# A change to a kernel

A Trainium2 kernel in raw Bass. Each change is traced through the code before it is run; then its result is given, and at the end why.

## The inputs

From the reference program:

~~~python
D_MODEL = 1024
BATCH = 1
SEQ = 512
DEPTH = 1
POOL_WINDOWS = (2, 4, 8, 16)
POOL_GROUPS = 4
POOL_GROUP_DIM = 128
POOL_WIDTH = POOL_GROUPS * POOL_GROUP_DIM
ATTN_HEADS = 8
ATTN_HEAD_DIM = 128
ATTN_WIDTH = ATTN_HEADS * ATTN_HEAD_DIM
KV_DIM = ATTN_HEAD_DIM
IDX_HEADS = 4
IDX_DIM = 64
TOPK_MAX = 256
Q_BLOCK = 128
N_BUCKETS = 32
MAX_DISTANCE = 128
N_MEM = 256
MEM_HEADS = 4
MEM_HEAD_DIM = 128
MEM_WIDTH = MEM_HEADS * MEM_HEAD_DIM
D_FF = -(-8 * D_MODEL // (3 * 256)) * 256
EPS = 1e-6
IN_SPLITS = (POOL_WIDTH, ATTN_WIDTH, KV_DIM, KV_DIM, IDX_HEADS * IDX_DIM, IDX_DIM, IDX_HEADS, D_MODEL, D_MODEL)
IN_WIDTH = sum(IN_SPLITS)
DEPTH_2 = 2
HEAD_DIM = 64
ATTN_WIDTH_2 = D_MODEL
N_Q_HEADS = ATTN_WIDTH_2 // HEAD_DIM
N_KV_HEADS = N_Q_HEADS // 4
Q_PER_KV = N_Q_HEADS // N_KV_HEADS
KV_WIDTH = N_KV_HEADS * HEAD_DIM
WINDOW = 128
ATTN_BLOCK = 128
D_INNER = D_MODEL
SSM_HEAD_DIM = 64
N_SSM_HEADS = D_INNER // SSM_HEAD_DIM
N_SSM_GROUPS = 2
D_STATE = 128
def setup_inputs(seed=0):
    out = dict(first_inputs(seed))
    for name, value in second_inputs(seed + 1).items():
        if name != "x":
            out[name + "_2"] = value
    return out
def setup_inputs(seed=0):
    import zlib
    import numpy as np
    out = dict(_drawn_inputs(seed))
    spreads = {}
    factors = {'norm_mix_post': 3.158,
     'pool_scale': 2.955,
     'norm_mem_pre': 3.69,
     'norm_mem_post': 3.562,
     'norm_ffn_pre': 3.335,
     'norm_ffn_post': 4.828,
     'conv_b_2': 7.653,
     'd_skip_2': 3.964,
     'ssm_norm_w_2': 24.552,
     'sinks_2': 4.912}
    for name, (base, spread) in spreads.items():
        noise = np.random.default_rng([zlib.crc32(name.encode()), seed]).standard_normal(out[name].shape)
        drawn = base * np.exp(spread * noise) if base else spread * noise
        out[name] = __import__('jax').numpy.asarray(drawn.astype(out[name].dtype))
    for name, factor in factors.items():
        out[name] = (out[name] * factor).astype(out[name].dtype)
    return out
~~~

## The kernel

This version passes the check below. Parts that the changes do not touch are left out, as marked.

~~~python
from contextlib import ExitStack
import numpy as np
import concourse.bass as bass
from concourse import mybir
F32 = mybir.dt.float32
F32R = mybir.dt.float32r
I32 = mybir.dt.int32
ALU = mybir.AluOpType
ACT = mybir.ActivationFunctionType
AX = mybir.AxisListType.X
P = 128
T = 512
NT = T // P
D = 1024
KD = D // P
BLOCKS = 8
RING = 4
KB = 1024
EPS1 = 1e-6
EPS2 = 1e-5
NEG = -1e30
TAKEN = -3e38
TOPK = 128
ALPHA = 4.0 ** 0.25
POOL_WINDOWS = (2, 4, 8, 16)
D_FF = 2816
KF = D_FF // P
NM = 256
WARM = 4
C_ID, C_ONE, C_CAUS, C_TRIL, C_DIST, C_HOT, C_INV, C_SLOPE = 0, 128, 256, 384, 512, 896, 1280, 1344
C_N = 1360
(Q_MIXPRE, Q_MIXPOST, Q_MEMPRE, Q_MEMKV, Q_MEMPOST, Q_FFNPRE, Q_FFNPOST, Q_PSCALE, Q_TAB) = \
    (0, 8, 16, 24, 32, 40, 48, 56, 60)
Q_N = 68
L_CW, L_CB, L_SKIP, L_NORM, L_LNG, L_LNB, L_SINK, L_DTB, L_ALOG, L_N = 0, 48, 60, 68, 76, 84, 92, 108, 109, 110
class Signal:
    def __init__(self, sem, step=1):
        self.sem, self.step, self.n, self.at = sem, step, 0, {}
    def add(self, *key):
        self.n += self.step
        assert self.at.setdefault(key, self.n) == self.n, key
        return self.sem, self.step
    def __call__(self, *key):
        return self.sem, self.at.get(key, 1)
class Counting:
    def nothing(self, *a, **k):
        return self
    matmul = transpose = activation = tensor_tensor = tensor_scalar = scalar_tensor_tensor = nothing
    tensor_copy = tensor_reduce = tensor_tensor_scan = reciprocal = max = match_replace = memset = nothing
    dma_start = wait_ge = then_inc = nothing
DMA_SIGNALS = ("par", "con", "lpar", "mem", "strip", "stored_rows", *(f"x{k}" for k in range(KD)),
# ... lines 52 to 58 stand in the diff
    "lo", "summed", "scaled", "step", "indexed", "chosen", "masked", "evened", "moved", "gated", "updated",
    "convolved", "decay", "chunked", "merged",
)
class Memory:
    def __init__(self, nc, ctx, ins, out):
        base = (nc.sbuf_base + 63) // 64 * 64
        def at(name, kb, shape, dt=F32):
            size = 4 * int(np.prod(shape[1:]))
            assert base + kb * KB + size <= nc.sbuf_top, (name, kb, size)
            return nc.alloc_sbuf_tensor_at(name, shape, dt, offset=base + int(kb * KB))
        self.ins, self.out = ins, out
        self.bank, self.unit = {}, {}
        self.X = at("X", 0, [P, KD, T])
        self.RAW = at("RAW", 16, [P, RING, BLOCKS * P])
        self.WH = at("WH", 32, [P, RING, BLOCKS * P], F32R)
        self.WL = at("WL", 48, [P, RING, BLOCKS * P], F32R)
        self.AH = at("AH", 64, [P, KD, T], F32R)
        self.AL = at("AL", 80, [P, KD, T], F32R)
        self.SUMS = at("SUMS", 111.5 + 92.5, [P, T])
        self.SQ = at("SQ", 96, [P, 2, T])
        self.RSTD = at("RSTD", 100, [P, 2, T])
        self.CON = at("CON", 104, [P, C_N])
        self.PAR = at("PAR", 109.375, [P, Q_N])
        self.LPARS = at("LPARS", 109.75, [P, 2, L_N])
        self.SINKB = at("SINKB", 110.6875, [P, 2, 16])
        self.ST = at("ST", 111.125, [P, 64])
        self.ONES = at("ONES", 111.375, [P, 8])
        Z = 111.5
        self.IDENT = self.CON[:, C_ID:C_ID + P]
        self.ONEC = self.CON[:, C_ONE:C_ONE + 1]
        self.psum = [ctx.enter_context(nc.psum_tensor(f"bank{b}", [P, T], F32)) for b in range(8)]
        self.kT = at("kT", Z + 0, [P, T])
        self.vTM = at("vTM", Z + 2, [P, NT, P])
        self.MSK = at("MSK", Z + 4, [P, 1280])
        self.STRIP = at("STRIP", Z + 9, [P, 8, 256])
# ... lines 94 to 156 left out
def over(t, n, w):
    return t.unsqueeze(2).to_broadcast([P, n, w])
# ... lines 159 to 162 left out
def sync_program(e, m, s, n_units):
    for u in range(n_units):
# ... lines 165 to 167 left out
        if u < RING:
            for k in ((1,), (2, 3), (4, 5), (6, 7))[u]:
                e.dma_start(m.X[:, k, :], m.ins["x"][:, k, :]).then_inc(*s[f"x{k}"].add())
# ... lines 171 to 173 left out
    for k in range(KD):
        e.wait_ge(*s["copied"]("ln", 1, k))
        e.dma_start(m.out[:, k, :], m.X[:, k, :]).then_inc(*s["stored"].add(k))
    e.wait_ge(*s["stored"](KD - 1))
def gpsimd_program(e, m, s, n_units):
    e.memset(m.UP[:, 0, 0:T], 0.0).then_inc(*s["zeros"].add())
    e.memset(m.ONES[:, :], 1.0).then_inc(*s["ones"].add())
    e.wait_ge(*s["rowed"]())
    e.dma_start(m.ins["scratch"], m.ROW[0:8, :].unsqueeze(1).to_broadcast([8, P, 384])).then_inc(*s["stored_rows"].add())
    for u in range(m.unit.get(("mixed", 3), 0) + 2, m.unit.get(("a", KD - 1), 0) + 1 + 1):
        e.wait_ge(*s["unit_hi"](u))
        e.tensor_tensor(m.WL[:, u % RING, :], m.RAW[:, u % RING, :], m.WH[:, u % RING, :].bitcast(F32), ALU.subtract).then_inc(
            *s["unit_low"].add(u))
    e.wait_ge(*s["stored_rows"]())
    e.dma_start(m.STRIP[:, :, :], m.ins["scratch"].rearrange("h p c -> h (p c)")[:, 127:127 + P * 383]
                .rearrange("h (p c) -> p h c", c=383)[:, :, 0:256]).then_inc(*s["strip"].add())
    for L in range(2):
        e.wait_ge(*s["decay"](L))
        e.dma_start(m.ins["decays"][L], m.acF[0:16, :]).then_inc(*s["rates"].add(L))
        e.wait_ge(*s["rates"](L))
        def decays(c, g):
            if c or g:
                e.wait_ge(*s["exped"]("decays", L, c if g else c - 1, 1 - g))
            e.dma_start(m.A[:, :, :], m.ins["decays"][L, 8 * g:8 * g + 8, c * P:(c + 1) * P].partition_broadcast(P)).then_inc(
                *s["rates_spread"].add(L, c, g))
        def weights(c, t):
            e.wait_ge(*s["moved"]("winweight", L, c, t))
            e.dma_start(m.ins["weights"][L, c, t].rearrange("h q p -> (h q) p"), m.WROW[t][:, :]).then_inc(
                *s["weights"].add(L, c, t))
            e.wait_ge(*s["weights"](L, c, t))
            if c:
                e.wait_ge(*s["evened"]("win", L, c - 1, t))
            elif t:
                e.wait_ge(*s["turned"]("dt", L))
            for hh in range(2):
                i = e.dma_start(m.WSP[t][64 * hh:64 * hh + 64, :],
                                m.ins["weights"][L, c, t, hh].rearrange("q p -> (q p)").partition_broadcast(64))
                i.then_inc(*s["weights_spread"].add(L, c, t, hh))
        decays(0, 0)
        for c in range(NT):
            decays(c, 1)
            weights(c, 0)
# ... lines 216 to 221 stand in the diff
    place = {"block": 0, "tile": 0}
    A_hi, A_lo = (lambda k: m.AH[:, k, :]), (lambda k: m.AL[:, k, :])
    def free(b):
        if b in emptied:
            e.wait_ge(*emptied[b])
    def product(o, hi, lo, nk, key, ks=None, cols=P, more=False, need=None, parts="hl"):
        for k in ks or range(nk):
            u, b = divmod(place["block"], BLOCKS)
            if b == 0 and "h" in parts:
                e.wait_ge(*split(m, s, u))
            if need:
                need(k)
            wh, wl = (t[:, u % RING, b * P:b * P + cols] for t in (m.WH, m.WL))
            if "h" in parts:
                w = e.matmul(o, wh, hi(k), start=k == 0, stop=False, skip_group_check=True)
                if b == 0 and u:
                    w.then_inc(*s["unit_read"].add(u - 1))
                w = e.matmul(o, wl, hi(k), start=False, stop=False, skip_group_check=True)
            if "l" in parts:
                w = e.matmul(o, wh, lo(k), start=False, stop=k == nk - 1, skip_group_check=True)
                if k == nk - 1:
                    w.then_inc(*s["tile"].add(*key))
                    m.unit[key] = u
            done = b == BLOCKS - 1 or (k == nk - 1 and not more)
            place["block"] = (u + 1) * BLOCKS if done else place["block"] + 1
    def next_bank():
        place["tile"] += 1
        return place["tile"] % 2
    def dense(hi, lo, nk, key, reader, n=T, **how):
        b = m.bank[key] = next_bank()
        free(b)
        product(psum[b][0:how.get("cols", P), 0:n], hi, lo, nk, key, **how)
        emptied[b] = s[reader](*key)
    def group(hi, lo, nk, keys, reader, stage, between=None, before=None):
        m.bank.update((key, 2 + i) for i, key in enumerate(keys))
        for k in range(nk):
# ... lines 258 to 261 left out
            for i, key in enumerate(keys):
                if k == 0:
                    free(2 + i)
# ... lines 265 to 271 left out
        for i, key in enumerate(keys):
            emptied[2 + i] = s[reader](*key)
    def mm(o, l, r, start, stop):
        return e.matmul(o, l, r, start=start, stop=stop, skip_group_check=True)
    def turn(o, a):
        k = a.shape[0]
        return e.transpose(o, a, m.IDENT[0:k, 0:k])
    def keep_at_work(n):
        free(5)
        for i in range(n):
            mm(psum[5][:, 0:256], m.IDENT, m.CON[:, 0:256], True, True)
    def total(key, n=KD, nt=NT):
        e.wait_ge(*s["summed"](key, n - 2))
        free(7)
        for q in range(nt):
            mm(psum[7][:, q:q + 1], m.SUMS[:, q * P:(q + 1) * P], m.ONEC, q == 0, False)
        e.wait_ge(*s["squared"](key, n - 1))
        for q in range(nt):
            w = mm(psum[7][:, q:q + 1], m.SQ[:, (n - 1) % 2, q * P:(q + 1) * P], m.ONEC, False, True)
        w.then_inc(*s["total"].add(key))
        emptied[7] = s["step"](key, "v")
    def spread(key, slot, c=None, nt=NT):
        c = 36 + 8 * slot if c is None else c
        e.wait_ge(*s["step"](key, "root"))
        free(6)
        for q in range(nt):
            w = mm(psum[6][:, q * P:(q + 1) * P], m.ST[:, c + q:c + q + 1].to_broadcast([P, P]), m.IDENT, q == 0, True)
        w.then_inc(*s["spread"].add(key))
        emptied[6] = s["updated"]("x", key, KD - 1) if key in ("out", "memout", "down") else s["rstd"](key)
    def shifted_total(L, k):
        e.wait_ge(*s["updated"]("z", L, k))
        first = k == KD - 2
        if first:
            free(6)
        for q in range(NT):
            w = mm(psum[6][:, q:q + 1], m.X[:, k, q * P:(q + 1) * P], m.ONEC, first and q == 0, not first)
        if first:
            e.wait_ge(*s["summed"](("ln", L), k))
            free(7)
            src = m.SUMS
        else:
            w.then_inc(*s["total"].add("rest", L))
            emptied[6] = s["step"](("ln", L), "rest")
            e.wait_ge(*s["squared"](("ln", L), k))
            src = m.SQ[:, k % 2, :]
        for q in range(NT):
            w = mm(psum[7][:, q:q + 1], src[:, q * P:(q + 1) * P], m.ONEC, first and q == 0, not first)
# ... lines 319 to 332 stand in the diff
    def mix_total():
        e.wait_ge(*s["con"]())
        total("mix")
    group(A_hi, A_lo, KD, [("ki",), ("qi", 0), ("qi", 1), ("k",)], "scaled", ("mix",), between=mix_total)
    dense(A_hi, A_lo, KD, ("v",), "scaled")
    spread("mix", 0)
    e.wait_ge(*s["scaled"]("ki"))
    for q in range(NT):
        w = e.transpose(psum[2][:, q * 4:q * 4 + 4], m.kI[64:68, q * P:(q + 1) * P], m.IDENT[64:68, 64:68])
    w.then_inc(*s["turned"].add("w"))
    emptied[2] = s["indexed"]("w")
    dense(A_hi, A_lo, KD, ("pool", 0), "scaled")
    e.wait_ge(*s["scaled"]("v"))
    free(5)
    for q in range(NT):
        w = turn(psum[5][:, q * P:(q + 1) * P], m.vF[:, q * P:(q + 1) * P])
    w.then_inc(*s["turned"].add("v"))
    emptied[5] = s["copied"]("v")
    def index_scores(q, heads=range(4)):
        keys = (q + 1) * P
        e.wait_ge(*s["scaled"]("qi", 1))
        e.wait_ge(*s["indexed"]("k"))
        for h in heads:
            half, b = slice(64 * (h % 2), 64 * (h % 2) + 64), 2 + h % 2
            free(b)
            mm(psum[b][:, 0:keys], m.qI[half, h // 2, q * P:(q + 1) * P], m.kI[half, 0:keys], True, True).then_inc(
                *s["scores"].add("index", q, h))
            emptied[b] = s["relu"](q, h)
    index_scores(1)
    for g in range(4):
        if g < 3:
            dense(A_hi, A_lo, KD, ("pool", g + 1), "scaled")
        if g == 0:
            free(4)
            mm(psum[4][0:8, 0:384], m.PAR[0:32, Q_TAB:Q_TAB + 8], m.CON[0:32, C_HOT:C_HOT + 384], True, True).then_inc(
                *s["rows"].add())
            emptied[4] = s["rowed"]()
# ... lines 370 to 392 left out
    def logits(h):
        t = h % 2
        e.wait_ge(*s["scaled"]("q", h))
        for q, (b, c, last) in ((0, (2, 0, 0)), (2, (2, 128, 1)), (1, (3, 0, 1)), (3, (4, 0, 1))):
            keys = (q + 1) * P
            if c == 0:
                free(b)
            w = mm(psum[b][:, c:c + keys], m.qC[:, t, q * P:(q + 1) * P], m.kT[:, 0:keys], c == 0, True)
            if last:
                w.then_inc(*s["scores"].add("att", h, b))
        for b in (2, 3, 4):
            emptied[b] = s["masked"](h, b)
    def turn_probs(h):
        t = h % 2
        e.wait_ge(*s["evened"](h))
        for b, blocks in ((5, (0,)), (6, (1, 3)), (7, (2,))):
            free(b)
# ... lines 410 to 415 left out
            emptied[b] = s["moved"](h) if b == 6 else s["copied"]("pt", h, b)
    def weigh_values(h):
# ... lines 418 to 421 left out
        free(b)
        for kb in range(NT):
            w = mm(psum[b][:, kb * P:T], m.vTM[:, kb, :], m.PT[:, t, TURN_AT[kb]:TURN_AT[kb] + T - kb * P],
                   kb == 0, kb == NT - 1)
        w.then_inc(*s["values"].add("att", h))
        emptied[b] = s["lo"]("att", h)
# ... lines 428 to 452 left out
    spread("memrows", 0, c=48, nt=2)
    for j in range(4):
        dense(lambda k: m.MH[:, k, :], lambda k: m.ML[:, k, :], KD, ("km", j), "scaled", n=NM,
              need=lambda k: e.wait_ge(*s["lo"]("memrows", k)))
        if j == 1:
            spread("out", 1)
    keep_at_work(8)
# ... lines 460 to 463 left out
    def value_unit(v):
        u = place["block"] // BLOCKS
        e.wait_ge(*split(m, s, u))
        for kk in range(2):
            k = 2 * v + kk
            for t in range(2):
                o, tk, w = psum[vb[t]][:, :], slice(t * P, (t + 1) * P), slice(kk * T, (kk + 1) * T)
                if k == 0:
                    free(vb[t])
                first = mm(o, m.MH[:, k, tk], m.WH[:, u % RING, w], k == 0, False)
                if kk == 0 and t == 0:
                    first.then_inc(*s["unit_read"].add(u - 1))
                mm(o, m.MH[:, k, tk], m.WL[:, u % RING, w], False, False)
                last = mm(o, m.ML[:, k, tk], m.WH[:, u % RING, w], False, k == KD - 1)
                if k == KD - 1:
                    last.then_inc(*s["tile"].add("vm", t))
                    emptied[vb[t]] = s["scaled"]("vm", t)
        place["block"] += BLOCKS
    def mem_logits(h):
        e.wait_ge(*s["scaled"]("qm", h))
        e.wait_ge(*s["scaled"]("km", 3))
        for q in range(NT):
            b = 2 + 2 * (h % 2) + q // 2
            if q % 2 == 0:
                free(b)
            w = mm(psum[b][:, (q % 2) * NM:(q % 2 + 1) * NM], m.qM[:, h, q * P:(q + 1) * P], m.kM[:, h, :],
                   q % 2 == 0, True)
            if q % 2:
                w.then_inc(*s["scores"].add("mem", h, q))
                emptied[b] = s["exped"]("mem", h, q)
    def mem_turn(h):
        t = h % 2
        e.wait_ge(*s["evened"]("mem", h))
        for b in range(2):
            free(b)
# ... lines 499 to 501 left out
            emptied[b] = s["moved"]("mem", h) if b else s["copied"]("pmt", h)
    def mem_values(h):
# ... lines 504 to 506 left out
        free(6)
        for b in range(2):
            w = mm(psum[6][:, :], m.vM[:, b, h * P:(h + 1) * P], m.PMT[:, h % 2, b * T:(b + 1) * T], b == 0, b == 1)
        w.then_inc(*s["values"].add("mem", h))
        emptied[6] = s["lo"]("mematt", h)
    value_unit(0)
    spread("mem", 0)
# ... lines 514 to 535 left out
    keep_at_work(4)
    spread("memout", 1)
    keep_at_work(5)
    group(A_hi, A_lo, KD, [("gate", 0), ("up", 0), ("gate", 1), ("up", 1)], "scaled", ("ffn",),
          between=lambda: total("ffn"))
    spread("ffn", 0)
# ... lines 542 to 548 left out
    keep_at_work(4)
    spread("down", 1)
    keep_at_work(5)
    for L in range(2):
# ... lines 553 to 558 left out
        for j in range(4, 12):
            dense(A_hi, A_lo, KD, ("xbc", L, j), "convolved")
            if j == 4:
                for i in range(2):
                    e.wait_ge(*s["copied"]("vw", L, i))
                    free(3 + i)
# ... lines 565 to 567 left out
                    emptied[3 + i] = s["moved"]("vw", L, i)
            if j == 6:
                e.wait_ge(*s["decay"](L))
                free(2)
                for c in range(NT):
# ... lines 573 to 575 left out
                    w = mm(psum[2][:, 128 + 16 * c:144 + 16 * c],
                           m.acF[0:16, (c + 1) * P - 1:(c + 1) * P].to_broadcast([16, P]), m.IDENT[0:16, 0:16], True, True)
                w.then_inc(*s["turned"].add("dt", L))
                emptied[2] = s["moved"]("dt", L)
# ... lines 580 to 582 left out
        def win_logits(c, t):
            e.wait_ge(*s["copied"]("qw", L, c, t))
            for q in (1, 2, 3, 0):
                for hh in range(2):
                    half = slice(64 * hh, 64 * hh + 64)
                    b, c0, n = 2 + 2 * hh + WIN_AT[q] // T, WIN_AT[q] % T, 256 if q else P
                    if c0 == 0:
                        free(b)
                    w = mm(psum[b][:, c0:c0 + n], m.qW[half, t, q * P:(q + 1) * P],
# ... lines 592 to 594 left out
            for hh in range(2):
                for b in (2 + 2 * hh, 3 + 2 * hh):
                    emptied[b] = s["masked"]("win", L, c, t, hh, b)
        def win_turn(c, t):
            for hh in range(2):
                pw = [m.PW[hh][:, WIN_AT[q]:WIN_AT[q] + (256 if q else P)] for q in range(NT)]
                e.wait_ge(*s["exped"]("win", L, c, t, hh))
                for kb in range(NT):
                    b, c0 = 2 + 2 * hh + kb // 2, (kb % 2) * 256
                    if c0 == 0:
                        free(b)
# ... lines 606 to 608 left out
                    if kb % 2:
                        w.then_inc(*s["turned"].add("win", L, c, t, hh, b))
                        emptied[b] = s["copied"]("pwt", L, c, t, hh, b)
        def win_weights(c, t):
            b = m.bank["winweight", L, c, t] = next_bank()
            e.wait_ge(*s["step"]("winweight", L, c, t))
            free(b)
            turn(psum[b][0:8, 0:P], m.ST[:, 48 + 8 * t:56 + 8 * t]).then_inc(*s["turned"].add("winweight", L, c, t))
            emptied[b] = s["moved"]("winweight", L, c, t)
        def win_values(c, t):
            e.wait_ge(*s["copied"]("pwt", L, c, t, 0, 3))
            e.wait_ge(*s["copied"]("pwt", L, c, t, 1, 5))
            free(6)
            for q in range(NT):
                for back in range(2 if q else 1):
                    for hh in range(2):
                        at = (q - 1) * 256 + P if back else q * 256
                        w = mm(psum[6][64 * hh:64 * hh + 64, q * P:(q + 1) * P],
# ... lines 627 to 629 left out
            emptied[6] = s["gated"]("win", L, c, t)
        def gate_half(c, t, part, b):
            if part == 0:
                m.bank["za", L, c, t] = b
                free(b)
            product(psum[b][:, :], A_hi, A_lo, KD, ("za", L, c, t), ks=range(4 * part, 4 * part + 4), more=part == 0)
            emptied[b] = s["gated"]("za", L, c, t)
        def chunk_begin(c):
            ck = slice(c * P, (c + 1) * P)
            b = m.bank["cb", L, c] = next_bank()
            free(b)
            for g in range(2):
                mm(psum[b][:, g * P:(g + 1) * P], m.bF[:, g, ck], m.cF[:, g, ck], g == 0, True)
# ... lines 643 to 645 left out
            emptied[b] = s["copied"]("bt", L, c)
        def chunk_x(c, g):
            b = m.bank["x", L, c, g] = next_bank()
            free(b)
# ... lines 650 to 652 left out
            emptied[b] = s["chunked"]("xdt", L, c, g)
        def chunk_state(c, g):
# ... lines 655 to 658 left out
            free(7)
            mm(psum[7][:, :], m.bT[:, c % 2, g, :], m.XDD[:, :], True, True).then_inc(*s["chunk"].add("state", L, c, g))
            emptied[7] = s["chunked"]("pv", L, c, g)
        def chunk_out(c, g):
            e.wait_ge(*s["chunked"]("mx", L, c, g))
            free(7)
            for h in range(8):
                hd = g * 8 + h
                o = psum[7][64 * (h % 2):64 * (h % 2) + 64, (h // 2) * P:(h // 2 + 1) * P]
                if c:
                    mm(o, m.PV[:, hd * 64:(hd + 1) * 64], m.CEX[:, h, :], h < 2, False)
                w = mm(o, m.XDT[:, hd * 64:(hd + 1) * 64], m.MX[:, h, :], h < 2 and c == 0, True)
            w.then_inc(*s["chunk"].add("y", L, c, g))
            emptied[7] = s["chunked"]("y", L, c, g)
# ... lines 673 to 703 left out
        for j in range(KD):
# ... lines 705 to 709 left out
            if j == 6:
                spread(("ssm", L, 0), 1)
        banks = [next_bank(), next_bank()]
        m.bank.update({("z", L, 0): banks[0], ("z", L, 1): banks[1]})
        O_hi, O_lo = (lambda k: m.OH[:, k, :]), (lambda k: m.OL[:, k, :])
        def two_tiles(ks):
            for k in ks:
                at = place["block"]
                for part in ("hi", "lo"):
                    e.wait_ge(*s[part]("layerout", L, k))
                    place["block"] = at
                    for i in range(2):
                        if k == 0 and part == "hi":
                            free(banks[i])
                        product(psum[banks[i]][:, :], O_hi, O_lo, 2 * KD, ("z", L, i), ks=[k], more=True, parts=part[0])
                        emptied[banks[i]] = s["updated"]("z", L, i)
        two_tiles(range(3))
        total(("ssm", L, 1), n=4)
        two_tiles(range(3, KD))
        spread(("ssm", L, 1), 0)
        two_tiles(range(KD, 2 * KD))
        for j in range(2, KD - 2):
            dense(O_hi, O_lo, 2 * KD, ("z", L, j), "updated")
        def shift():
            e.wait_ge(*s["summed"]("z", L, KD - 3))
            free(6)
            mm(psum[6][:, :], m.CON[:, C_ONE:C_ONE + P], m.SUMS[:, :], True, True).then_inc(*s["total"].add("shift", L))
            emptied[6] = s["rstd"]("shift", L)
        for j, at, between in ((KD - 2, 4, shift), (KD - 1, 2 * KD - 4, lambda: shifted_total(L, KD - 2))):
            key = ("z", L, j)
            b = m.bank[key] = next_bank()
            free(b)
            product(psum[b][:, :], O_hi, O_lo, 2 * KD, key, ks=range(at), more=True)
            between()
# ... lines 744 to 751 stand in the diff
    return place["block"] // BLOCKS
def scalar_program(e, m, s, n_units):
    fed = [0]
    def feed(last):
        for u in range(fed[0], min(last + 1, n_units)):
            e.wait_ge(*s[f"raw{u % RING}"](u))
            if u >= RING:
                e.wait_ge(*s["unit_read"](u - RING))
            e.activation(m.WH[:, u % RING, :], m.RAW[:, u % RING, :], ACT.Copy).then_inc(*s["unit_hi"].add(u))
        fed[0] = max(fed[0], last + 1)
    def bank(*key):
        return m.psum[m.bank[key]][:, :]
    def copy(o, src, signal, *key, scale=1.0):
        e.activation(o, src, ACT.Copy, scale=scale).then_inc(*s[signal].add(*key))
    def square(key, k, src, nt=NT):
        w = nt * P
        if k > 2:
            e.wait_ge(*s["summed"](key, k - 2))
        o = m.SQ[:, k % 2, 0:w] if k else m.SUMS[:, 0:w]
        e.activation(o, src, ACT.Square).then_inc(*s["squared"].add(key, k))
    def rstd(key, slot, nt=NT):
        e.wait_ge(*s["spread"](key))
        copy(m.RSTD[:, slot, 0:nt * P], m.psum[6][:, 0:nt * P], "rstd", key)
    def tanh(o, src, *key, scale=0.5):
        e.activation(o, src, ACT.Tanh, scale=scale).then_inc(*s["tanhed"].add(*key))
    def feed_group(first, k):
        if k % 2:
            feed(first + 3 + k // 2)
    def x_group(stage, gain, update, first):
        for k in range(KD):
            e.wait_ge(*s["updated"]("x", update, k))
            copy(m.AH[:, k, :], m.X[:, k, :], "hi", stage, k, scale=gain(k))
            square(stage, k, m.X[:, k, :])
            feed_group(first, k)
    def project(stage, Y, j):
        e.wait_ge(*s["tile"](stage, j))
        square(stage, j, bank(stage, j))
        copy(Y[:, j, :], bank(stage, j), "copied", stage, j)
    e.dma_start(m.PAR[:, :], m.ins["par"]).then_inc(*s["par"].add())
    e.dma_start(m.X[:, 0, :], m.ins["x"][:, 0, :]).then_inc(*s["x0"].add())
    e.wait_ge(*s["par"]())
    for k in range(KD):
# ... lines 794 to 796 left out
        copy(m.AH[:, k, :], m.X[:, k, :], "hi", "mix", k, scale=m.PAR[:, Q_MIXPRE + k:Q_MIXPRE + k + 1])
        square("mix", k, m.X[:, k, :])
    feed(m.unit["v",] + 3)
    rstd("mix", 0)
    feed(m.unit["pool", 0] + 3)
    e.wait_ge(*s["turned"]("v"))
    copy(m.vTM[:, :, :].rearrange("p a b -> p (a b)"), m.psum[5][:, :], "copied", "v")
# ... lines 804 to 814 left out
    for g in range(4):
        e.wait_ge(*s["step"]("pooled", g))
        copy(m.BH[:, g, :], m.UP[:, 1 + g % 2, 16:T + 16], "hi", "pooled", g)
        feed(m.unit["pool", g] + 4)
        if g == 0:
            e.wait_ge(*s["rows"]())
            copy(m.ROW[0:8, :], m.psum[4][0:8, 0:384], "rowed")
# ... lines 822 to 827 left out
    for g in range(4):
        e.wait_ge(*s["tile"]("mixed", g))
        copy(m.BH[:, 4 + g, :], bank("mixed", g), "hi", "mixed", g, scale=m.PAR[:, Q_PSCALE + g:Q_PSCALE + g + 1])
# ... lines 831 to 840 left out
    def exponents(h):
        t = h % 2
        for q in (1, 2, 3, 0):
            pr = m.PR[:, t, MASK_AT[q]:MASK_AT[q] + (q + 1) * P]
            e.wait_ge(*s["step"]("max", h, q))
            e.activation(pr, pr, ACT.Exp, bias=m.ST[:, 4 * t + q:4 * t + q + 1],
                         accum_out=m.ST[:, 8 + 4 * t + q:9 + 4 * t + q]).then_inc(*s["exped"].add("att", h, q))
        feed(m.unit["q", h] + 3)
    def probs_out(h):
        for b, c, n in ((5, TURN_AT[0], 512), (7, TURN_AT[2], 256)):
            e.wait_ge(*s["turned"]("att", h, b))
            copy(m.PT[:, h % 2, c:c + n], m.psum[b][:, 0:n], "copied", "pt", h, b)
    def att_hi(h):
        e.wait_ge(*s["values"]("att", h))
        copy(m.BH[:, h, :], bank("att", h), "hi", "att", h)
# ... lines 856 to 875 left out
    for k in range(KD):
        e.wait_ge(*s["step"]("merge", k))
        copy(m.AH[:, k, :], m.G[:, k, :], "hi", "merged", k, scale=0.5)
# ... lines 879 to 882 left out
    for k in range(KD):
        copy(m.MH[:, k, :], m.memX[:, k, :], "hi", "memrows", k, scale=m.PAR[:, Q_MEMKV + k:Q_MEMKV + k + 1])
# ... lines 885 to 896 left out
    rstd("memrows", 0, nt=2)
# ... lines 898 to 900 left out
    rstd("mem", 0)
    vm = m.unit["qm", 0] + 1
    feed(vm + 3)
    def mem_exponents(h):
# ... lines 905 to 908 left out
        for q in range(NT):
            b = 2 + 2 * t + q // 2
            e.activation(m.PM[:, t, q * NM:(q + 1) * NM], m.psum[b][:, (q % 2) * NM:(q % 2 + 1) * NM], ACT.Exp,
                         scale=ATT_SCALE, bias=m.ST[:, 4 * t + q:4 * t + q + 1],
                         accum_out=m.ST[:, 8 + 4 * t + q:9 + 4 * t + q]).then_inc(*s["exped"].add("mem", h, q))
    def mem_probs_out(h):
        e.wait_ge(*s["turned"]("mem", h, 0))
        copy(m.PMT[:, h % 2, 0:T], m.psum[0][:, :], "copied", "pmt", h)
    def mem_hi(h):
        e.wait_ge(*s["values"]("mem", h))
        copy(m.MAH[:, h, :], m.psum[6][:, :], "hi", "mematt", h)
# ... lines 920 to 941 left out
    rstd("ffn", 0)
# ... lines 943 to 946 left out
    def d_hi(j):
        e.wait_ge(*s["scaled"]("up", j))
        copy(m.DH[:, j, :], m.HG[:, j % 2, :], "hi", "d", j, scale=0.5)
# ... lines 950 to 961 left out
    for k in range(KD):
        e.wait_ge(*s["updated"]("x", "down", k))
        copy(m.AH[:, k, :], m.X[:, k, :], "hi", "layer", 0, k)
        feed_group(m.unit["down", KD - 1] + 1, k)
    for L in range(2):
# ... lines 967 to 979 left out
        def key_value(name, o, i):
            e.wait_ge(*s["tile"](name, L, i))
            copy(o[:, i, :], bank(name, L, i), "copied", name, L, i)
            feed(m.unit[name, L, i] + 4)
        for j in range(1, 12):
# ... lines 985 to 1000 left out
            if j == 3:
                e.activation(m.ST[0:16, 56:57], m.LPARS[0:16, L, L_ALOG:L_ALOG + 1], ACT.Exp).then_inc(
# ... lines 1003 to 1012 left out
        def win_query(c, t):
            e.wait_ge(*s["tile"]("qw", L, c, t))
            copy(m.qW[:, t, :], bank("qw", L, c, t), "copied", "qw", L, c, t)
            feed(m.unit["qw", L, c, t] + 3)
        def b_turned(c):
            e.wait_ge(*s["chunk"]("cb", L, c))
            e.wait_ge(*s["chunked"]("cbt", L, c))
            copy(m.bT[:, c % 2, :, :].rearrange("p a b -> p (a b)"), bank("cb", L, c)[:, 256:512], "copied", "bt", L, c)
        def win_exponents(c, t, hh):
            z, hc = 12 * (2 * t + hh), (c * 2 + t) * 2 + hh
            e.wait_ge(*s["step"]("winmax", L, c, t, hh))
            for q in range(NT):
                pw = m.PW[hh][:, WIN_AT[q]:WIN_AT[q] + (256 if q else P)]
                e.activation(pw, pw, ACT.Exp, scale=0.125, bias=m.ST[:, z + q:z + q + 1],
                             accum_out=m.ST[:, z + 4 + q:z + 5 + q])
            e.activation(m.ST[:, z + 8:z + 12], m.ST[:, z:z + 4], ACT.Exp, bias=m.SINKB[:, L, hc:hc + 1]).then_inc(
                *s["exped"].add("win", L, c, t, hh))
        def win_probs_out(c, t):
            for hh in range(2):
                for b, c0, n in ((2 + 2 * hh, 0, 512), (3 + 2 * hh, 512, 384)):
                    e.wait_ge(*s["turned"]("win", L, c, t, hh, b))
                    copy(m.PWT[hh][:, c0:c0 + n], m.psum[b][:, 0:n], "copied", "pwt", L, c, t, hh, b)
# ... lines 1035 to 1067 left out
        def out_hi(k):
# ... lines 1069 to 1071 left out
            copy(m.OH[:, k, :], src, "hi", "layerout", L, k)
        for j in range(KD):
            if j == 6:
                rstd(("ssm", L, 0), 1)
            e.wait_ge(*s["tile"]("zs", L, j))
            if j == KD - 1:
                out_hi(0)
                out_hi(1)
            if j > 1:
                e.wait_ge(*s["step"]("ssm y", L, j - 2))
            elif j == 0:
                e.wait_ge(*s["chunk"]("y", L, NT - 1, 0))
                e.wait_ge(*s["evened"]("win", L, NT - 1, 0))
            tanh(m.ACV[:, j % 2, :], bank("zs", L, j), "zs", L, j)
            feed(m.unit["zs", L, j] + 3)
            e.wait_ge(*s["step"]("ssm y", L, j))
            if j == 4:
                e.wait_ge(*s["total"](("ssm", L, 0)))
            square(("ssm", L, j // 4), j % 4, m.XS[:, j, :])
        first = m.unit["zs", L, KD - 1] + 1
        for k in range(2, KD + 4):
            out_hi(k)
            if k in (3, 9, 11):
                feed(first + {3: 3, 9: 4, 11: 5}[k])
        rstd(("ssm", L, 1), 0)
        for k in range(KD + 4, 2 * KD):
            out_hi(k)
        last = m.unit["z", L, KD - 3]
        feed(last + 3)
        e.wait_ge(*s["total"]("shift", L))
        copy(m.RSTD[:, 0, :], m.psum[6][:, :], "rstd", "shift", L, scale=1.0 / ((KD - 2) * P))
        feed(last + 4)
        for k in range(KD):
            e.wait_ge(*s["updated"]("z", L, k) if k > KD - 3 else s["step"]("centred", L, k))
# ... lines 1106 to 1111 stand in the diff
                         bias=m.LPARS[:, L, L_LNB + k:L_LNB + k + 1]).then_inc(*s["copied"].add("ln", L, k))
            if L == 0:
                e.wait_ge(*s["copied"]("ln", L, k))
                copy(m.AH[:, k, :], m.X[:, k, :], "hi", "layer", 1, k)
                feed_group(m.unit["z", 0, KD - 1] + 1, k)
def vector_program(e, m, s, n_units):
    ST = m.ST
    fed = [0]
    def feed(last):
        for u in range(fed[0], min(last + 1, n_units)):
            j = u % RING
            if low_by_gpsimd(m, u):
                continue
            e.wait_ge(*s["unit_hi"](u))
            e.tensor_tensor(m.WL[:, j, :], m.RAW[:, j, :], m.WH[:, j, :].bitcast(F32), ALU.subtract).then_inc(
                *s["unit_split"].add(u))
        fed[0] = max(fed[0], last + 1)
    def feed_group(first, k):
        if k > 1 and k % 2:
            feed(first + 2 + k // 2)
    R0, R1 = m.RSTD[:, 0, :], m.RSTD[:, 1, :]
    def bank(*key):
        return m.psum[m.bank[key]][:, :]
    def stt(o, a, c, b, op0, op1):
        return e.scalar_tensor_tensor(out=o, in0=a, scalar=c, in1=b, op0=op0, op1=op1)
    def step(*key):
        return s["step"].add(*key)
    def after(*key):
        e.wait_ge(*s["step"](*key))
    def low(o, src, hi, *key, scale=1.0):
        e.wait_ge(*s["hi"](*key))
        stt(o, src, scale, hi.bitcast(F32), ALU.mult, ALU.subtract).then_inc(*s["lo"].add(*key))
    def add_square(key, k, nt=NT):
        w = nt * P
# ... lines 1146 to 1149 left out
    def inverse_root(key, slot, eps, scale=1.0 / D, nt=NT, c=None):
        c = 36 + 8 * slot if c is None else c
        v, r, t, u = ST[:, 32:32 + nt], ST[:, c:c + nt], ST[:, 40:40 + nt], ST[:, 52:52 + nt]
# ... lines 1153 to 1155 left out
        root(key, v, r, t, u)
    def root(key, v, r, t, u):
# ... lines 1158 to 1168 left out
        stt(r, t, 1.875, r, ALU.add, ALU.mult).then_inc(*step(key, "near root"))
        after(key, "near root")
# ... lines 1171 to 1174 left out
        stt(r, t, 1.5, r, ALU.add, ALU.mult).then_inc(*step(key, "root"))
# ... lines 1176 to 1178 left out
    def update(stage, Y, gain, k):
        stt(Y[:, k, :], Y[:, k, :], m.PAR[:, gain + k:gain + k + 1], m.psum[6][:, :], ALU.mult, ALU.mult).then_inc(*step("y", stage, k))
        after("y", stage, k)
        e.tensor_tensor(m.X[:, k, :], m.X[:, k, :], Y[:, k, :], ALU.add).then_inc(*s["updated"].add("x", stage, k))
    def x_lo(stage, base, k):
        low(m.AL[:, k, :], m.X[:, k, :], m.AH[:, k, :], stage, k, scale=m.PAR[:, base + k:base + k + 1])
        if k > 1:
            add_square(stage, k - 1)
    def x_group(stage, base, before, Y, gain, first):
        e.wait_ge(*s["spread"](before))
# ... lines 1189 to 1206 left out
    e.wait_ge(*s["rstd"]("mix"))
    scaled(m.kI[0:68, :], bank("ki")[0:68, :], "ki", by=m.RSTD[0:68, 0, :])
# ... lines 1209 to 1253 left out
    for g, win in enumerate(POOL_WINDOWS):
# ... lines 1255 to 1266 left out
        stt(src[:, N0:N1], src[:, N0:N1], 1.0 / win, U[:, N0:N1], ALU.mult, ALU.subtract).then_inc(*step("mean", g))
        after("mean", g)
        e.tensor_tensor(src[:, N0:N0 + 16], dst[:, N0:N0 + 16], U[:, N0:N0 + 16], ALU.subtract).then_inc(*step("pooled", g))
# ... lines 1270 to 1309 left out
    def masks(h):
# ... lines 1311 to 1319 left out
        e.tensor_tensor(near, near, m.STRIP[:, h:h + 1, :].to_broadcast([P, 3, 256]), ALU.add)
        near = m.PR[:, t, MASK_AT[0]:MASK_AT[0] + P]
        e.tensor_tensor(near, near, m.STRIP[:, h, P:256], ALU.add).then_inc(*step("near", h))
    def maxima(h):
        t = h % 2
        after("near", h)
        for q in (1, 2, 3, 0):
            e.tensor_reduce(ST[:, 4 * t + q:4 * t + q + 1], m.PR[:, t, MASK_AT[q]:MASK_AT[q] + (q + 1) * P], AX, ALU.max,
                            negate=True).then_inc(*step("max", h, q))
    def normalise(h):
        t = h % 2
        den = ST[:, 8 + 4 * t:12 + 4 * t]
# ... lines 1332 to 1403 left out
    e.wait_ge(*s["rstd"]("memrows"))
    for j in range(4):
        scaled(m.kM[:, j, :], bank("km", j)[:, 0:NM], "km", j, by=m.RSTD[:, 0, 0:NM])
# ... lines 1407 to 1409 left out
    e.wait_ge(*s["rstd"]("mem"))
    for h in range(4):
        scaled(m.qM[:, h, :], bank("qm", h), "qm", h)
    def mem_logits(h):
        t = h % 2
        mx = ST[:, 4 * t:4 * t + 4]
# ... lines 1416 to 1421 left out
    def mem_normalise(h):
        t = h % 2
        den = ST[:, 8 + 4 * t:12 + 4 * t]
# ... lines 1425 to 1441 left out
    for t in range(2):
        e.wait_ge(*s["tile"]("vm", t))
        e.tensor_scalar(m.vM[:, t, :], bank("vm", t), ST[:, 48 + t:49 + t], None, ALU.mult, ALU.bypass).then_inc(
# ... lines 1445 to 1468 left out
    e.wait_ge(*s["rstd"]("ffn"))
# ... lines 1470 to 1486 left out
        for L in range(2):
# ... lines 1488 to 1506 left out
    e.wait_ge(*s["spread"]("down"))
    for k in range(KD):
        update("down", m.YF, Q_FFNPOST, k)
        low(m.AL[:, k, :], m.X[:, k, :], m.AH[:, k, :], "layer", 0, k)
        feed_group(m.unit["down", KD - 1] + 1, k)
    for L in range(2):
# ... lines 1513 to 1530 left out
        dt, a16 = m.dtF[0:16, :], ST[0:16, 56:57]
        def decay_steps(n):
# ... lines 1533 to 1539 left out
            elif n == 2:
# ... lines 1541 to 1543 left out
                e.tensor_tensor(e1, e1, t1, ALU.subtract).then_inc(*step("rest", L))
# ... lines 1545 to 1555 left out
            elif n == 4:
                after("rate", L)
                e.wait_ge(*s["ones"]())
                for c in range(NT):
                    ck = slice(c * P, (c + 1) * P)
                    i = e.tensor_tensor_scan(m.acF[0:16, ck], m.ONES[0:16, 0:1].to_broadcast([16, P]), v[:, ck], 0.0,
# ... lines 1562 to 1566 left out
        for j in range(1, 12):
# ... lines 1568 to 1593 left out
            if j == 8:
# ... lines 1595 to 1598 left out
                e.tensor_tensor(m.TM[:, 3, :], m.TM[:, 2, :], m.TM[:, 1, :], ALU.subtract).then_inc(*step("end", L))
# ... lines 1600 to 1602 left out
        def chunk_begin(c):
            e.wait_ge(*s["chunk"]("cb", L, c))
            e.tensor_tensor(m.CBT[:, :, :], bank("cb", L, c)[:, 0:256].rearrange("p (g l) -> p g l", g=2),
                            m.CON[:, C_TRIL:C_TRIL + P].unsqueeze(1).to_broadcast([P, 2, P]), ALU.mult).then_inc(
# ... lines 1607 to 1612 left out
        def win_logits(c, t, hh):
            z, hc, b = 12 * (2 * t + hh), (c * 2 + t) * 2 + hh, 2 + 2 * hh
            PW, slope, mx = m.PW[hh], m.CON[:, C_SLOPE + hc:C_SLOPE + hc + 1], ST[:, z:z + 4]
            e.wait_ge(*s["scores"]("win", L, c, t, hh, b))
            stt(PW[:, 0:512].rearrange("p (a b) -> p a b", a=2),
                m.CON[:, C_DIST:C_DIST + 256].unsqueeze(1).to_broadcast([P, 2, 256]), slope,
# ... lines 1619 to 1629 left out
        def win_weights(c, t):
            pair = ST[:, 24 * t:24 * t + 24].rearrange("p (h a) -> p h a", h=2)
# ... lines 1632 to 1635 left out
            e.reciprocal(ST[:, 48 + 8 * t:56 + 8 * t].rearrange("p (h a) -> p h a", h=2), den).then_inc(
                *step("winweight", L, c, t))
        def chunk_decays(c, g):
# ... lines 1639 to 1641 left out
            i = e.tensor_tensor(m.MX[:, :, :], m.MX[:, :, :], m.CBT[:, g:g + 1, :].to_broadcast([P, 8, P]), ALU.mult)
            if c:
                i = e.tensor_tensor(m.CEX[:, :, :], m.CEX[:, :, :],
                                    m.cF[:, g:g + 1, c * P:(c + 1) * P].to_broadcast([P, 8, P]), ALU.mult)
# ... lines 1646 to 1725 left out
        def gain(k, slot):
            y = m.XS[:, k, :]
            stt(y, y, LP[:, L_NORM + k:L_NORM + k + 1], m.RSTD[:, slot, :], ALU.mult, ALU.mult).then_inc(*step("gain", L, k))
# ... lines 1729 to 1731 left out
        for j in range(KD):
# ... lines 1733 to 1755 left out
            if j == 6:
                e.wait_ge(*s["rstd"](("ssm", L, 0)))
# ... lines 1758 to 1768 left out
                feed(first + 4 + k // 2)
        e.wait_ge(*s["rstd"](("ssm", L, 1)))
        for k in range(4, KD):
            gain(k, 0)
            out_lo(KD + k)
        for j in range(KD - 2):
            if j > 1:
                feed(m.unit["z", L, j] + 3)
            else:
                feed(m.unit["z", L, 0] + 3 + j)
            e.wait_ge(*s["tile"]("z", L, j))
            stt(m.X[:, j, :], m.X[:, j, :], ALPHA, bank("z", L, j), ALU.mult, ALU.add).then_inc(*s["updated"].add("z", L, j))
            if j:
                e.wait_ge(*s["updated"]("z", L, j))
                if j > 1:
                    e.wait_ge(*s["summed"]("z", L, j - 1))
                e.tensor_tensor(m.SUMS[:, :], m.X[:, 0, :] if j == 1 else m.SUMS[:, :], m.X[:, j, :], ALU.add).then_inc(
                    *s["summed"].add("z", L, j))
        last = m.unit["z", L, KD - 3]
        e.wait_ge(*s["rstd"]("shift", L))
        for j in (KD - 2, KD - 1):
            stt(m.X[:, j, :], m.X[:, j, :], ALPHA, R0, ALU.mult, ALU.subtract).then_inc(*step("short", L, j))
        feed(last + 4)
        for j in range(KD - 2):
            e.tensor_tensor(m.X[:, j, :], m.X[:, j, :], R0, ALU.subtract).then_inc(*step("centred", L, j))
            if j > 1:
                add_square(("ln", L), j - 1)
        feed(last + 5)
        for j in (KD - 2, KD - 1):
            e.wait_ge(*s["tile"]("z", L, j))
            after("short", L, j)
            e.tensor_tensor(m.X[:, j, :], m.X[:, j, :], bank("z", L, j), ALU.add).then_inc(*s["updated"].add("z", L, j))
            if j == KD - 2:
                add_square(("ln", L), j - 1)
                feed(last + 6)
# ... lines 1804 to 1810 stand in the diff
        e.tensor_tensor(t, d, d, ALU.mult).then_inc(*step(key, "rest squared"))
        after(key, "rest squared")
        e.tensor_scalar(t, t, -EPS2, None, ALU.add, ALU.bypass).then_inc(*step(key, "less eps"))
        e.wait_ge(*s["total"](key))
        after(key, "less eps")
# ... lines 1816 to 1832 stand in the diff
def build(nc, ins, out, n_units):
    ctx = ExitStack()
    with ctx:
        s = {n: Signal(ctx.enter_context(nc.semaphore(f"s_{n}")), 16 if n in DMA_SIGNALS else 1) for n in SIGNALS}
        m = Memory(nc, ctx, ins, out)
        for engines in ([Counting()] * 5, (nc.tensor, nc.scalar, nc.vector, nc.gpsimd, nc.sync)):
            for signal in s.values():
                signal.n = 0
            pe, act, dve, pool, sp = engines
            assert tensor_program(pe, m, s) == n_units
            scalar_program(act, m, s, n_units)
            vector_program(dve, m, s, n_units)
            gpsimd_program(pool, m, s, n_units)
            sync_program(sp, m, s, n_units)
def _tiles(w, group=P):
    k, n = w.shape
    return [[w[a:a + P, c:c + P] for a in range(0, k, P)] for c in range(0, n, P)]
def _units(blocks):
    res = []
    for a in range(0, len(blocks), BLOCKS):
        u = np.zeros((P, BLOCKS, P), np.float32)
        for j, b in enumerate(blocks[a:a + BLOCKS]):
            u[:b.shape[0], j, :b.shape[1]] = b
        res.append(u.reshape(P, BLOCKS * P))
    return res
PAIRS = [(8 * t + j, 8 * t + 4 + j) for j in range(4) for t in range(2)]
HEADS = [h for pair in PAIRS for h in pair]
def _stream(w):
    s = []
    win = w["w_in"]
    c = np.cumsum([0, 512, 1024, 128, 128, 256, 64, 4, 1024, 1024])
    cut = lambda m, a, b: m[:, a:b]
    pool, q, k, v, qi, kiw, gp, ga = (cut(win, c[0], c[1]), cut(win, c[1], c[2]), cut(win, c[2], c[3]),
                                     cut(win, c[3], c[4]), cut(win, c[4], c[5]), cut(win, c[5], c[7]),
                                     cut(win, c[7], c[8]), cut(win, c[8], c[9]))
    flat = lambda t: [b for col in t for b in col]
    add = lambda t: s.extend(_units(flat(t)))
    each = lambda t: [s.extend(_units(col)) for col in t]
    add_group = lambda t: s.extend(_units([col[k] for k in range(len(t[0])) for col in t]))
    add_group(_tiles(np.concatenate([kiw, np.zeros((D, P - 68), np.float32), qi, k], axis=1)))
# ... lines 1873 to 1904 left out
    for L in range(2):
# ... lines 1906 to 1927 left out
def _constants():
    import math
    con = np.zeros((P, C_N), np.float32)
# ... lines 1931 to 1951 left out
def _params(w):
    par = np.zeros((P, Q_N), np.float32)
# ... lines 1954 to 1959 left out
    lp = np.zeros((P, 2, L_N), np.float32)
    for L in range(2):
# ... lines 1962 to 1989 left out
~~~

## The check

Each version is built for the chip and then run in the instruction-level simulator with its race detector on. The run must end, and the outputs must be finite and agree with the reference within bounds. A version can fail by a data race, a semaphore race, a deadlock, NaN or inf, wrong values, a read of memory that it has not written, or a refusal by the build. The simulator fills memory that was never written with NaN and refuses most reads of bytes that still belong to an earlier tile.

## Change 1, to the kernel above

~~~diff
--- before.py
+++ after.py
@@ -52,7 +52,7 @@
                *(f"raw{j}" for j in range(RING)), "rates", "rates_spread", "weights", "weights_spread", "stored")
 SIGNALS = (
     *DMA_SIGNALS,
-    "ones", "zeros",
+    "rest_off", "ones", "zeros",
     "unit_hi", "unit_split", "unit_low",
     "unit_read", "tile", "total", "spread", "turned", "scores", "values", "rows", "chunk",
     "hi", "squared", "rstd", "copied", "relu", "rowed", "exped", "tanhed", "conv_begun",
@@ -216,6 +216,9 @@
             if c < NT - 1:
                 decays(c + 1, 0)
             weights(c, 1)
+        e.wait_ge(*s["rstd"]("rest", L))
+        for k in range(3, KD):
+            e.tensor_tensor(m.X[:, k, :], m.X[:, k, :], m.RSTD[:, 1, :], ALU.subtract).then_inc(*s["rest_off"].add(L, k))
 def tensor_program(e, m, s):
     psum = m.psum
     emptied = {}
@@ -319,14 +322,13 @@
         if not first:
             w.then_inc(*s["total"].add(("ln", L)))
             emptied[7] = s["step"](("ln", L), "v")
-    def shifted_spread(L):
-        for b, c, made in ((6, 44, "root"), (7, 60, "offset")):
-            e.wait_ge(*s["step"](("ln", L), made))
-            free(b)
-            for q in range(NT):
-                w = mm(psum[b][:, q * P:(q + 1) * P], m.ST[:, c + q:c + q + 1].to_broadcast([P, P]), m.IDENT, q == 0, True)
-            w.then_inc(*s["spread"].add(("ln", L), b))
-            emptied[b] = s["step"]("offset", L, KD - 1)
+    def shifted_spread(L, b, c, made, reader):
+        e.wait_ge(*s["step"](("ln", L), made))
+        free(b)
+        for q in range(NT):
+            w = mm(psum[b][:, q * P:(q + 1) * P], m.ST[:, c + q:c + q + 1].to_broadcast([P, P]), m.IDENT, q == 0, True)
+        w.then_inc(*s["spread"].add(("ln", L), b))
+        emptied[b] = reader
     e.wait_ge(*s["zeros"]())
     for i in range(WARM):
         mm(psum[7][:, :], m.UP[:, 0, 0:P], m.UP[:, 0, 0:T], True, True)
@@ -744,8 +746,8 @@
             product(psum[b][:, :], O_hi, O_lo, 2 * KD, key, ks=range(at, 2 * KD))
             emptied[b] = s["updated"](*key)
         shifted_total(L, KD - 1)
-        keep_at_work(4)
-        shifted_spread(L)
+        shifted_spread(L, 6, 56, "rest", s["step"]("rest off", L, 2))
+        shifted_spread(L, 7, 44, "root", s["step"]("offset", L, KD - 1))
         if L == 0:
             keep_at_work(5)
         place["tile"] += place["tile"] % 2
@@ -1106,6 +1108,8 @@
             square(("ln", L), k, m.X[:, k, :])
             if k in (1, 5, 6):
                 feed(last + {1: 5, 5: 6, 6: 7}[k])
+        e.wait_ge(*s["spread"](("ln", L), 6))
+        copy(m.RSTD[:, 1, :], m.psum[6][:, :], "rstd", "rest", L)
         for k in range(KD):
             e.wait_ge(*s["step"]("offset", L, k))
             e.activation(m.X[:, k, :], m.X[:, k, :], ACT.Identity, scale=m.LPARS[:, L, L_LNG + k:L_LNG + k + 1],
@@ -1804,7 +1808,7 @@
                 add_square(("ln", L), j)
                 feed(last + 7)
         key = ("ln", L)
-        v, r, t, u, d, dr = (ST[:, c:c + NT] for c in (32, 44, 40, 52, 56, 60))
+        v, r, t, u, d = (ST[:, c:c + NT] for c in (32, 44, 40, 52, 56))
         e.wait_ge(*s["total"]("rest", L))
         e.tensor_scalar(d, m.psum[6][:, 0:NT], 1.0 / D, None, ALU.mult, ALU.bypass).then_inc(*step(key, "rest"))
         after(key, "rest")
@@ -1816,17 +1820,16 @@
         stt(v, m.psum[7][:, 0:NT], 1.0 / D, t, ALU.mult, ALU.subtract).then_inc(*step(key, "v"))
         after(key, "v")
         root(key, v, r, t, u)
-        after(key, "root")
-        e.tensor_tensor(dr, d, r, ALU.mult).then_inc(*step(key, "offset"))
-        e.wait_ge(*s["spread"](key, 6))
+        e.wait_ge(*s["rstd"]("rest", L))
+        for j in range(3):
+            x = m.X[:, j, :]
+            e.tensor_tensor(x, x, m.psum[6][:, :], ALU.subtract).then_inc(*step("rest off", L, j))
+        e.wait_ge(*s["spread"](key, 7))
         for j in range(KD + 1):
             if j < KD:
                 x = m.X[:, j, :]
-                e.tensor_tensor(x, x, m.psum[6][:, :], ALU.mult).then_inc(*step("even", L, j))
-                after("even", L, j)
-                if j == 0:
-                    e.wait_ge(*s["spread"](key, 7))
-                e.tensor_tensor(x, x, m.psum[7][:, :], ALU.subtract).then_inc(*step("offset", L, j))
+                e.wait_ge(*s["step"]("rest off", L, j) if j < 3 else s["rest_off"](L, j))
+                e.tensor_tensor(x, x, m.psum[7][:, :], ALU.mult).then_inc(*step("offset", L, j))
             if L == 0 and j:
                 low(m.AL[:, j - 1, :], m.X[:, j - 1, :], m.AH[:, j - 1, :], "layer", 1, j - 1)
                 feed_group(m.unit["z", 0, KD - 1] + 1, j - 1)
~~~

### Trace

1. The diff, hunk by hunk.
   - `SIGNALS` gains `"rest_off"`, a one-step semaphore that is not in `DMA_SIGNALS`.
   - `gpsimd_program` ends each `L` with a wait on `rstd("rest", L)` and five in-place subtractions on `m.X[:, 3..7, :]`, reading `m.RSTD[:, 1, :]`.
   - `shifted_spread` becomes one spread per call, with bank, ST column, step and reader as arguments.
   - The caller drops `keep_at_work(4)`. It spreads ST 56..59 into bank 6 after `"rest"`, then ST 44..47 into bank 7 after `"root"`.
   - `scalar_program` waits for spread 6 and copies bank 6 into `RSTD[:, 1, :]`, signalling `rstd("rest", L)`.
   - `vector_program` drops `dr` (ST 60..63), subtracts bank 6 from X 0..2, then multiplies all eight X slices by bank 7.

2. Arithmetic first. The old form was `x*r - d*r`, with `dr` made by `e.tensor_tensor(dr, d, r, ALU.mult)`. The new form is `(x - d)*r`. Bank 6 receives `m.ST[:, c + q:c + q + 1].to_broadcast([P, P])` against `m.IDENT` with c = 56. Element (any row, token n) is then ST[n, 56+q], which is d. Bank 7 with c = 44 is r. Slices 0..2 lose d on vector, 3..7 lose d on gpsimd, and all 0..7 are multiplied once. Each slice is treated exactly once, so the value agrees up to rounding.

3. Are names and counts consistent? Spread 6 waits `s["step"](("ln", L), "rest")`, and vector adds `step(key, "rest")` with key `("ln", L)`. `"root"` is added in `root` as `step(key, "root")`. The reader keys `("rest off", L, 2)` and `("offset", L, KD - 1)` are both added by vector. In the counting pass a missing key gives 1. The second pass resets `n` but keeps `at`, so reader arguments evaluated then hold the real thresholds. `copy(..., "rstd", "rest", L)` matches both waits, and `rest_off` is keyed (L, 3..7) on both sides. All close.

4. Does anything overwrite d while PE reads it? `root(key, v, r, t, u)` gets columns 32, 44, 40 and 52, each four wide: 32..35, 44..47, 40..43, 52..55. Column 56 is outside them. PE may therefore read ST 56..59 while vector computes the root. Later writers include the ScalarE exponent into `m.ST[0:16, 56:57]` and `win_weights` into 48+8t, both in the next layer. ScalarE has itself waited on spread 6, and vector on spread 7, which PE issues after spread 6. The Trainium skill's TensorE page states that matmuls complete in program order. Closed.

5. Bank 6. `shifted_total(L, KD - 1)` sets `emptied[6]` to the `"rest"` step, whose instruction is the `tensor_scalar` reading bank 6. Spread 6 waits for that, so the overwrite is ordered. The first matmul has start true at q = 0 and q = 1..3 false, over disjoint 128-column slices. By the skill's PSUM page the first clears the whole bank's bits and the others overwrite.

6. Could ScalarE and VectorE read bank 6 together, a collision even for two reads? ScalarE reads it in `copy(m.RSTD[:, 1, :], m.psum[6][:, :], "rstd", "rest", L)`. Vector stands at `e.wait_ge(*s["rstd"]("rest", L))` before its three reads. Its bank 6 read in the `"rest"` step comes before spread 6, which waits for it; after that come bank 7 for v and otherwise ST alone in the printed part of `root`. Closed by that wait. The next bank 6 writer waits for `("rest off", L, 2)`, the last vector read, which follows the ScalarE copy through the same wait.

7. Bank 7. The reader of the totals is `"v"`, and spread 7 waits `"root"`, a later count of the same in-order engine. Vector waits `s["spread"](key, 7)` before `ALU.mult`. `emptied[7]` is offset 7, the last read. Vector reads bank 6 while PE may write bank 7: different banks.

8. `RSTD[:, 1, :]` was last used by the SSM half, spread in slot 1 and read by vector `gain`. Is the new ScalarE write after those reads? Spread 6 depends on vector's `"rest"` step, issued after all the gains. The VectorE queue is strict FIFO, and that step has itself waited on `total("rest", L)`. In the other direction, gpsimd reads the slot for L = 0 and the slot is rewritten in layer 1. Vector waits for `rest_off(0, 3)` up to `(0, 7)` before offsets 3..7, ScalarE waits those offsets before its normalisation, and layer 1 follows. Slot 0 is not touched. Closed.

9. X slices under gpsimd. Writers before: vector `"centred"` for 3..5, vector `"updated"` for 6 and 7. Both precede `"rest"`, and PE also waits `updated("z", L, k)` for 6 and 7. Readers before: ScalarE `square(("ln", L), k, m.X[:, k, :])`, all eight ahead of the copy in ScalarE's FIFO, and PE's `m.X[:, k, ...]` total matmuls, ahead of spread 6 in PE order. So `rstd("rest", L)` covers all of them. For slices 0..2 the same wait covers the vector subtraction against those squares.

10. X after gpsimd. Vector trip j = 0 waits step `"rest off", L, 0`; trip 3 waits `rest_off(L, 3)`; trip 7 waits `rest_off(L, 7)`; trip 8 has no slice and only the low part. ScalarE waits `offset(L, k)` before rewriting X k. At j = 4 vector may run slice 4 while gpsimd runs slice 5: distinct bytes. Within vector, the same-engine dependency between subtraction and multiply has an explicit wait, which the VectorE page says is needed.

11. Is the gpsimd instruction legal? Operands are fp32 [P, 512] in SBUF only, `X` and `RSTD`. The PSUM copy went through ScalarE for that purpose. All operands start at partition 0. Each Q7 core works on its own partitions and no instruction reads another core's output. The shared port only delays. Closed.

12. Cycles of waiting? Chain: vector `"rest"` → PE spread 6 → ScalarE copy → vector and gpsimd subtraction. Vector runs `root` without needing these, so spread 7 follows. ScalarE reaches its new wait after all squares and `feed(last+7)`. The oldest unit that feed needs is last+3, whose `unit_read` PE gives when z tile 7 begins unit last+4, before `shifted_total(L, KD - 1)`. The ("ln", L) total needs squares that precede the new ScalarE wait. Gpsimd blocks at `rstd("rest", 0)` after finishing `weights(NT-1, 1)`. Its next duty is `decay(1)`, which comes after layer 0's normalisation. Its split units are all ahead of the L loop, so none waits behind the new block. No cycle.

13. Removed waits. `after(key, "root")` served `dr` only; PE waits root itself. `keep_at_work(4)` only wrote bank 5 and waited on its emptying. `emptied[5]` is retained, so the next writer still waits.

14. Semaphore safety. `step` is incremented by vector in the printed code, `rstd` by ScalarE, and `rest_off` by gpsimd only. Each new count is monotonic on one engine. One added semaphore leaves the named set below the 256 on the core, of which some are reserved. SBUF does not grow.

15. Weighing. The riskiest new access is gpsimd's in-place write to X 3..7, next to ScalarE squares and PE totals; `e.wait_ge(*s["rstd"]("rest", L))` closes its front and `s["rest_off"](L, j)` its back. The second is bank 6 shared by two readers, closed by vector's own `rstd` wait. No fault was found; the remaining doubt is in lines left out, such as the middle of `root`. The forecast is a pass.

Verdict before the run: it passes the check (chance of passing: 92 in 100).

### Result

The version passed the check.

## Why change 1 passed

A near version failed with a data race:

~~~text
PsumBankConflict: PSUM bank conflict (core 0): DVE READ(bank6) and the earlier Activation READ(bank6) both use PSUM bank 6, partitions 0-31, and nothing orders them: the earlier instruction is Activation instruction #782 and engine DVE is only synchronized with Activation instructions through #781.
Prior Instruction I-10664 : ACT Activation wait:S[s_spread]>=10 out=[dt.float32@RSTD_57_set+512:[[1024, 128], [1, 512]]] in=[dt.float32@bank6_set:[[512, 128], [1, 512]], 0, 1, 0] func=ActivationFunctionType.Copy  update:S[s_rstd]++1
[cut]
~~~

From that version to this one:

~~~diff
--- before.py
+++ after.py
@@ -1821,5 +1821,5 @@
         after(key, "v")
         root(key, v, r, t, u)
-        e.wait_ge(*s["spread"](key, 6))
+        e.wait_ge(*s["rstd"]("rest", L))
         for j in range(3):
             x = m.X[:, j, :]
~~~

The easiest place to break was bank 6 after spread 6, because it gains a second reader on another engine. ScalarE runs `copy(m.RSTD[:, 1, :], m.psum[6][:, :], "rstd", "rest", L)`, and VectorE subtracts `m.psum[6][:, :]` from X slices 0 to 2. The passing version places `e.wait_ge(*s["rstd"]("rest", L))` before the first subtraction. The copy's completion increments that signal, so the two reads cannot overlap.

The near version waited on `s["spread"](key, 6)` instead. That orders both readers after TensorE but not against each other. Its message names this pair: a DVE read of bank 6 and the earlier Activation read I-10664, which writes RSTD at offset 512 and increments `s_rstd`. DVE was synchronized only through Activation #781, and the copy is #782.

The deciding rule is in the message and in the Trainium skill's PSUM page: two engines on one bank and quadrant collide, reads against reads included. The `rstd` wait loses nothing, since the copy itself waits for spread 6.

GpSimd reads the SBUF copy, so it never touches PSUM. The same `rstd` signal covers its start, and `s["rest_off"](L, j)` covers the multiplies of slices 3 to 7. The next writer of bank 6 waits for `("rest off", L, 2)`.

The trace in hindsight. The forecast was right. Step 6 decided it: it asked whether the two engines could read bank 6 together and closed the question with VectorE's `rstd` wait, the one line that the near version lacks. Steps 9 and 10 closed the GpSimd handover at both ends. Step 6 speaks only for "the printed part of `root`", and the closing doubt was in the same left-out lines; the pass settles that doubt for the simulator. Behaviour on the chip is not run. Step 13 omits the removed `after("even", L, j)`, whose place is taken by the per-slice waits that step 10 checks.

To carry over. When a change gives a PSUM bank a second reader on another engine, check that one reader waits for the other's completion signal, because a shared wait on the producer leaves the two reads unordered.
